# Transformer layer: gated-linear and latent attention mixers, then gated feed-forward

A Trainium2 kernel in Tile, and a series of changes to it. Each change is traced through the code, then its result is given.

The kernel runs one transformer layer on 512 tokens of width 2048: linear-attention and latent-attention mixers, an output projection, and a gated feed-forward with normalisations between them. Weights stream by DMA into ring tiles; the scalar engine rounds each to a float32r high part, the vector engine and in places GpSimd form the low part, and three matmuls per product accumulate in PSUM. The gate, up and down projections use a seven-product block scheme, whose partial sums build up in PSUM banks and in SBUF accumulators. One software pipeline walks the list `items`, running the `pre_`, `tops` and `post` entries of each index around that item's matmuls. Recorded tile accesses order the engines, and pool slots such as the 62 of tag `u` limit how far work runs ahead.

## The inputs

The reference program's inputs, by name, type and shape:

~~~text
x: float32 [1, 512, 2048]
positions: int32 [1, 512]
attn_pre_norm: float32 [1, 2048]
w_in: float32 [1, 2048, 4688]
gla_gate_w2: float32 [1, 16, 256]
gla_gate_b: float32 [1, 256]
gla_out_norm: float32 [1, 128]
hgrn_lb_logits: float32 [1, 512]
hgrn_out_norm: float32 [1, 128]
mla_q_norm: float32 [1, 512]
mla_wq_b: float32 [1, 512, 1536]
mla_kv_norm: float32 [1, 512]
mla_wkv_b: float32 [1, 512, 2048]
mla_out_norm: float32 [1, 1024]
w_out: float32 [1, 2048, 2048]
attn_post_norm: float32 [1, 2048]
ffn_pre_norm: float32 [1, 2048]
w_gate: float32 [1, 2048, 5632]
w_up: float32 [1, 2048, 5632]
w_down: float32 [1, 5632, 2048]
ffn_post_norm: float32 [1, 2048]
~~~

## The kernel

This version passes the check below. Parts that the changes do not touch are left out, as marked.

~~~python
from contextlib import ExitStack
import numpy as np
import concourse.bass as bass
import concourse.tile as tile
from concourse import mybir
F32 = mybir.dt.float32
F32R = mybir.dt.float32r
I32 = mybir.dt.int32
U8 = mybir.dt.uint8
AF = mybir.ActivationFunctionType
ALU = mybir.AluOpType
PSUM = bass.MemoryType.PSUM
P = 128
S = 512
D = 2048
KT = D // P
DFF = 5632
FT = DFF // P
EPS = 1e-6
NTT = S // P
NU = 62
NMIX = 15
NR = 3
NEA = 8
NPRE = 24
NUNIT = FT
LOGEXP = "natural_log_exp_and_others"
NPOOL = 16
NWARM = 8
LEVELS = (64, 32, 16, 8, 4, 2, 1)
O_GQ, O_GK, O_GV, O_GLOW, O_GOUT = 0, 256, 512, 1024, 1040
O_HQ, O_HF, O_HI, O_HOUT = 1552, 2064, 2576, 3088
O_QC, O_KVC, O_KPE = 3600, 4112, 4624
C_PRE, C_POST, C_FFN = 0, 16, 32
C_MQ, C_MKV, C_MO = 48, 52, 56
C_GO, C_HO, C_LB, C_GB = 64, 65, 66, 70
C_INVF, C_SGN = 72, 73
NCC = 74
TWO_PI = 2.0 * np.pi
M23 = float(1.5 * 2 ** 23)
M34 = float(1.5 * 2 ** 34)
def _bits12(v):
    m, e = np.frexp(v)
    return float(np.ldexp(np.floor(m * 4096.0), e - 12))
CW1 = _bits12(TWO_PI)
CW2 = _bits12(TWO_PI - CW1)
CW3 = float(np.float32(TWO_PI - CW1 - CW2))
class Net:
    def __init__(self, tc, t, out):
        self.tc = tc
        self.nc = tc.nc
        self.t = t
        self.out = out
        self.uid = 0
    def nm(self, s):
        self.uid += 1
        return f"{s}{self.uid}"
    def u(self, dt=F32):
        return self.U.tile([P, 512], dt, tag="u", name=self.nm("u"))
    def mx(self, dt=F32):
        return self.M.tile([P, 512], dt, tag="m", name=self.nm("m"))
    def sm(self, n=4, dt=F32):
        return self.C.tile([P, 8], dt, tag="small", name=self.nm("sm"), bufs=20)[:, :n]
    def acc(self):
        return self.PA.tile([P, 512], F32, tag="acc", name=self.nm("acc"))
    def aux(self):
        return self.PX.tile([P, 512], F32, tag="aux", name=self.nm("aux"))
    def hp(self, off=40000):
        return self.tc.high_priority(off)
    def wload(self, src, n=1024):
        st = self.R.tile([P, 1024], F32, tag="ws", name=self.nm("ws"), bufs=NR)[:, :n]
        self.nc.sync.dma_start(st, src)
        return st
    def whi(self, st, n=1024):
        h = self.R.tile([P, 1024], F32R, tag="wh", name=self.nm("wh"), bufs=NR)[:, :n]
        self.nc.scalar.activation(h, st, AF.Copy)
        return h
    def wlo(self, st, h, n=1024, pool=0):
        nc = self.nc
        lo = self.R.tile([P, 1024], F32R, tag="wl", name=self.nm("wl"), bufs=NR)[:, :n]
        d = n - pool
        nc.vector.tensor_tensor(lo[:, :d], st[:, :d], h[:, :d], op=ALU.subtract)
        if pool:
            nc.gpsimd.tensor_tensor(lo[:, d:], st[:, d:], h[:, d:], op=ALU.subtract)
        return lo
    def wsplit(self, src, n=1024):
        with self.hp():
            st = self.wload(src, n)
            h = self.whi(st, n)
            return h, self.wlo(st, h, n)
    def mm3(self, ps, ah, al, bh, bl, start, stop):
        mm = self.nc.tensor.matmul
        mm(ps, lhsT=ah, rhs=bh, start=start, stop=False)
        mm(ps, lhsT=ah, rhs=bl, start=False, stop=False)
        mm(ps, lhsT=al, rhs=bh, start=False, stop=stop)
    def split(self, src, hi=None, lo=None, alloc=None):
        alloc = alloc or self.u
        hi = alloc(F32R) if hi is None else hi
        lo = alloc(F32R) if lo is None else lo
        self.nc.scalar.activation(hi, src, AF.Copy)
        self.nc.vector.tensor_tensor(lo, src, hi, op=ALU.subtract)
        return hi, lo
    def gemm_fm(self, w, blk, xs, evac, ps=None):
        nk = len(xs)
        ps = ps or [self.acc(), self.acc()]
        for kc in range(nk // 4):
            wh, wl = self.wsplit(w[blk, kc])
            for k4 in range(4):
                k = kc * 4 + k4
                xh, xl = xs[k]
                for c in range(2):
                    sl = slice(k4 * 256 + c * P, k4 * 256 + (c + 1) * P)
                    self.mm3(ps[c], wh[:, sl], wl[:, sl], xh, xl, k == 0, k == nk - 1)
        with self.hp():
            for c in range(2):
                evac(c, ps[c])
    def gemm_tm(self, w, blk, xs, evac):
        nk = len(xs)
        ps = [self.acc() for _ in range(NTT)]
        for kc in range(nk // 2):
            wh, wl = self.wsplit(w[blk, kc])
            for k2 in range(2):
                k = kc * 2 + k2
                xh, xl = xs[k]
                ws = slice(k2 * 512, (k2 + 1) * 512)
                for tt in range(NTT):
                    ts = slice(tt * P, (tt + 1) * P)
                    self.mm3(ps[tt], xh[:, ts], xl[:, ts], wh[:, ws], wl[:, ws],
                             k == 0, k == nk - 1)
        with self.hp():
            for tt in range(NTT):
                evac(tt, ps[tt])
    def rstd(self, ss, n, cols, eng=None):
        nc = self.nc
        eng = eng or nc.vector
        v = self.sm(cols)
        nc.vector.tensor_scalar(v, ss, 1.0 / n, EPS, op0=ALU.mult, op1=ALU.add)
        ii = self.sm(cols, I32)
        nc.vector.tensor_scalar(ii, v.bitcast(I32), 1, None, op0=ALU.logical_shift_right)
        y = self.sm(cols)
        nc.vector.tensor_scalar(y.bitcast(I32), ii, -1.0, 1597463007.0,
                                op0=ALU.mult, op1=ALU.add)
        w = self.sm(cols)
        eng.tensor_scalar(v, v, -0.5, None, op0=ALU.mult)
        for _ in range(3):
            eng.tensor_tensor(w, y, y, op=ALU.mult)
            eng.tensor_tensor(w, w, v, op=ALU.mult)
            if eng is nc.vector:
                eng.scalar_tensor_tensor(y, w, 1.5, y, op0=ALU.add, op1=ALU.mult)
            else:
                eng.tensor_scalar(w, w, 1.5, None, op0=ALU.add)
                eng.tensor_tensor(y, y, w, op=ALU.mult)
        return y
    def colsum(self, sqs, ps=None):
        ps = self.aux()[:, :NTT] if ps is None else ps
        for tt in range(NTT):
            for i, sq in enumerate(sqs):
                self.nc.tensor.matmul(ps[:, tt:tt + 1], lhsT=sq[:, tt * P:(tt + 1) * P],
                                      rhs=self.one, start=i == 0, stop=i == len(sqs) - 1)
        return ps
    def bcast(self, r):
        ps = self.aux()
        for tt in range(NTT):
            self.nc.tensor.matmul(ps[:, tt * P:(tt + 1) * P],
                                  lhsT=r[:, tt:tt + 1].broadcast_to([P, P]),
                                  rhs=self.ident, start=True, stop=True)
        return ps
    def colrms(self, sqs, n):
        return self.rstd(self.colsum(sqs), n, NTT)
    def run(self, ctx):
        tc, nc, t = self.tc, self.nc, self.t
        E = ctx.enter_context
        self.C = E(tc.tile_pool(name="cst", bufs=1))
        self.R = E(tc.tile_pool(name="ring", bufs=1))
        self.U = E(tc.tile_pool(name="uni", bufs=NU))
        self.PA = E(tc.tile_pool(name="pacc", bufs=4, space=PSUM))
        self.PX = E(tc.tile_pool(name="paux", bufs=4, space=PSUM))
        nc.scalar.preload_act_table_set(LOGEXP)
        self.consts()
        with tc.tile_pool(name="mix", bufs=NMIX) as self.M:
            c = lambda shape, dt, name: self.M.tile(shape, dt, name=name, bufs=1)
            self.rmask = c([P, 512], F32, "rmask")
            self.causal = c([P, 640], F32, "causal")
            self.w2 = c([P, 256], F32, "w2")
            self.rbx = c([P, 512], F32, "rbx")
# ... lines 186 to 188 left out
        with tc.tile_pool(name="ec", bufs=1, reuse_waits="tile") as self.EC:
            self.wout()
    def consts(self):
        nc, t = self.nc, self.t
        c = lambda shape, dt, name: self.C.tile(shape, dt, name=name)
        self.col = c([P, NCC], F32, "col")
        with self.hp():
            nc.sync.dma_start(self.col, t["cols"])
        self.ident = c([P, P], F32, "ident")
        self.one = c([P, 1], F32, "one")
        nc.gpsimd.memset(self.one, 1.0)
        self.lmask = c([P, 7 * 64], U8, "lmask")
    def g(self, i):
        return self.col[:, i:i + 1]
# ... lines 203 to 218 left out
    def wfirst(self, src):
        nc = self.nc
        r = [self.R.tile([P, 1024], dt, tag=tag, name=self.nm(tag), bufs=NR)
# ... lines 222 to 233 left out
    def first_blocks(self, w, evac):
# ... lines 235 to 242 left out
        for kc in range(KT // 4):
            for b in range(2):
                if kc == 0 and b == 0:
                    wh, wl = self.wfirst(w[b, kc])
                else:
                    wh, wl = self.wsplit(w[b, kc])
                if b == 1 and kc < 3:
                    for k in range(kc * 4 + 4, kc * 4 + 8):
                        self.load_xk(k)
# ... lines 252 to 258 left out
        self.rx = self.C.tile([P, NTT], F32, name="rx")
# ... lines 260 to 271 left out
    def mixer(self):
        nc, t = self.nc, self.t
        wf, wt = t["wf"], t["wt"]
        def scaled(dst, fn=None, mul=None):
            def ev(c, ps):
                o = self.u()
                dst.append(o)
                if mul is None:
                    nc.vector.tensor_tensor(o, ps, self.rbx, op=ALU.mult)
                else:
                    nc.vector.scalar_tensor_tensor(o, ps, mul, self.rbx,
                                                   op0=ALU.mult, op1=ALU.mult)
                if fn is not None:
                    nc.scalar.activation(o, o, fn)
            return ev
        def tokmaj(dst, fn=AF.Copy):
            def ev(tt, ps):
                o = self.u()
                dst.append(o)
                nc.scalar.activation(o, ps, fn, scale=self.rx[:, tt:tt + 1])
            return ev
# ... lines 293 to 301 left out
        def hgrn(h):
            k, b = self.hgrn_prep(h, hf[h])
            yield
            yield from self.gla_group(hq[h], k, b, 1.0, [(hi, h, 0, P, 4 + h)], done)
        def gla(p):
            b = self.gla_prep(p, kpe)
            yield
            yield from self.gla_group(gq[p], gk[p], b, 1.0 / 16.0,
                                      [(gv, 2 * p, 0, 64, 2 * p),
                                       (gv, 2 * p + 1, 64, 128, 2 * p + 1)], done)
        def weave(*gens):
            gens = list(gens)
            while gens:
                for g in list(gens):
                    if next(g, 0) == 0:
                        gens.remove(g)
# ... lines 318 to 345 left out
        def finish():
            for idx, o, r in done:
                sg = gates[2 + idx // 4]
                hs = slice(idx % 4 * P, (idx % 4 + 1) * P)
                for c in range(NTT):
                    cs = slice(c * P, (c + 1) * P)
                    nc.vector.scalar_tensor_tensor(o[:, cs], o[:, cs], r[:, c:c + 1],
                                                   sg[c][:, hs], op0=ALU.mult, op1=ALU.mult)
                y[idx] = o
# ... lines 355 to 361 left out
    def prep_lb(self):
        nc = self.nc
        lg = self.col[:, C_LB:C_LB + 4]
        c = lambda n: self.C.tile([P, 4], F32, name=n)
# ... lines 366 to 377 left out
    def softlog(self, src, bias=0.0):
        nc = self.nc
        l = self.mx()
        nc.scalar.activation(l, src, AF.Abs, bias=bias)
        nc.scalar.activation(l, l, AF.Exp, scale=-1.0)
        nc.scalar.activation(l, l, AF.Ln, bias=1.0)
        return l
    def scan(self, lg):
        b = self.mx()
        self.nc.vector.tensor_tensor_scan(b, self.rmask, lg, 0.0, op0=ALU.mult, op1=ALU.add)
        return b
    def hgrn_prep(self, h, x):
        nc = self.nc
        l = self.softlog(x)
        nc.vector.scalar_tensor_tensor(x, x, 0.0, l, op0=ALU.min, op1=ALU.subtract)
        nc.vector.tensor_scalar(x, x, self.lbc[:, h:h + 1], None, op0=ALU.add)
        l2 = self.softlog(x, self.lbn[:, h:h + 1])
        nc.vector.scalar_tensor_tensor(l, x, self.lba[:, h:h + 1], l2, op0=ALU.max, op1=ALU.add)
        b = self.scan(l)
        nc.scalar.activation(x, l, AF.Exp)
        nc.vector.tensor_scalar(x, x, -1.0, 1.0, op0=ALU.mult, op1=ALU.add)
        return x, b
# ... lines 400 to 412 left out
    def gla_prep(self, p, low):
        nc = self.nc
        ps = self.aux()
        nc.tensor.matmul(ps, lhsT=self.w2[64:80, p * P:(p + 1) * P], rhs=low[64:80, :],
                         start=True, stop=True)
        z = self.mx()
        nc.scalar.activation(z, ps, AF.Identity, bias=self.g(C_GB + p))
        l = self.softlog(z)
        nc.vector.scalar_tensor_tensor(z, z, 0.0, l, op0=ALU.min, op1=ALU.subtract)
        return self.scan(z)
    def gla_group(self, q, k, b, esc, heads, done):
# ... lines 424 to 426 left out
        A = []
# ... lines 428 to 440 left out
        for li, s in enumerate(LEVELS):
# ... lines 442 to 455 left out
            if li < 2:
                nc.gpsimd.tensor_tensor(kt, k, d, op=ALU.mult)
            elif s > 1:
                nc.gpsimd.tensor_tensor(v3(kt)[:, :, 0, :], v3(k)[:, :, 0, :], dv[:, :, 0, :],
                                        op=ALU.mult)
# ... lines 461 to 476 left out
            else:
                qt = self.M.tile([P, 256], F32, tag="qt", name=self.nm("qt"), bufs=4)
# ... lines 479 to 545 left out
    def rope_tables(self):
# ... lines 547 to 549 left out
        V = nc.vector
# ... lines 551 to 567 left out
    def rope(self, x, p1, y):
        nc = self.nc
        xs = self.mx()
        for b in range(0, p1, 64):
            nc.scalar.copy(xs[b:b + 32], x[b + 32:b + 64])
            nc.scalar.copy(xs[b + 32:b + 64], x[b:b + 32])
        nc.gpsimd.tensor_tensor(xs[:p1], xs[:p1], self.sinT[:p1], op=ALU.mult)
        nc.vector.tensor_tensor(y[:p1], x[:p1], self.cosT[:p1], op=ALU.mult)
        nc.vector.tensor_tensor(y[:p1], y[:p1], xs[:p1], op=ALU.add)
    def rope_k(self, low):
        nc = self.nc
        y = self.mx()
        self.rope(low, 64, y)
        nc.scalar.copy(y[64:128], y[0:64])
        self.split(y, self.kph, self.kpl)
# ... lines 583 to 595 left out
    def mla(self, qn, kvn, y):
# ... lines 597 to 605 left out
                def ev_v(tt, ps):
                    o = self.u()
                    nc.scalar.copy(o, ps)
                    v.append(o)
# ... lines 610 to 670 left out
        def transp(s, nk):
            pt = self.aux()
            for c in range(0, nk, P):
                nc.tensor.transpose(pt[:, c:c + P], s[:, c:c + P], self.ident)
            pT = self.mx()
            nc.scalar.copy(pT[:, :nk], pt[:, :nk])
            return pT
# ... lines 678 to 707 left out
        NUN = 8 * NTT
        for i in range(NUN + 3):
            if i < NUN:
                su[i] = scores(i // NTT, i % NTT)
            if i % NTT == 1 and i // NTT + 2 < 8:
                stage = prep(i // NTT + 2)
                next(stage)
# ... lines 715 to 728 left out
    def wout_chunk(self, y, b, kc, ps, ts=slice(0, S)):
        wh, wl = self.wsplit(self.t["wo"][b, kc])
        for k4 in range(4):
            k = kc * 4 + k4
            yh, yl = y[k]
            for c in range(2):
                sl = slice(k4 * 256 + c * P, k4 * 256 + (c + 1) * P)
                self.mm3(ps[c][:, ts], wh[:, sl], wl[:, sl], yh[:, ts], yl[:, ts],
                         k % 8 == 0, k % 8 == 7)
# ... lines 738 to 755 left out
    def wout(self):
# ... lines 757 to 759 left out
        with ExitStack() as ea:
            self.M = ea.enter_context(tc.tile_pool(name="ea", bufs=NEA, reuse_waits="tile"))
# ... lines 762 to 772 left out
    def ev(self):
        return self.EC.tile([P, 256], F32, tag="ev", name=self.nm("ev"), bufs=5)
    def gv(self):
        return self.EC.tile([P, 512], F32, tag="g", name=self.nm("g"), bufs=4)
    def bridge(self, q01, ea):
        tc, nc, t, y = self.tc, self.nc, self.t, self.y
        H = (slice(0, 256), slice(256, 512))
        tt_ = nc.vector.tensor_tensor
        x2d, hd, pcd = t["x2d"], t["hd"], t["pcd"]
        ss = self.C.tile([P, 16], F32, name="ss2")
# ... lines 783 to 785 left out
        hq = lambda: self.M.tile([P, 256], F32, tag="hq", name=self.nm("hq"), bufs=12)
        rm = [self.EC.tile([P, 256], F32, name=f"rm{i}") for i in range(2)]
        r2 = [self.EC.tile([P, 256], F32, name=f"r2{i}") for i in range(2)]
        def at(d, i, f, *args):
            d.setdefault(i, []).append((f, args))
        def ocolsum():
            rs["o"] = self.colsum([self.ssum])
        def orstd():
            rs["o"] = self.rstd(rs["o"], 1024, NTT)
        def obcast():
            rs["o"] = self.bcast(rs["o"])
        def ocopy():
            self.rbm = self.u()
            nc.scalar.copy(self.rbm, rs["o"])
        def ofix(k):
            m, q = self.ms[k], q01[k // 2][k % 2]
            nc.gpsimd.tensor_tensor(q, q, self.rbm, op=ALU.mult)
            nc.gpsimd.tensor_tensor(m, m, q, op=ALU.add)
            sq = mss if k == 0 else q
            nc.scalar.activation(sq, m, AF.Square)
            if k:
                nc.gpsimd.tensor_tensor(mss, mss, sq, op=ALU.add)
# ... lines 808 to 836 left out
        def colsum(hf):
            p = self.aux()
            for i in range(2):
                tt = 2 * hf + i
                ws = [mss[:, tt * P:(tt + 1) * P]]
                ws += [q[:, i * P:(i + 1) * P] for q in sqs[7, hf]]
                for j, wq in enumerate(ws):
                    nc.tensor.matmul(p[:, i:i + 1], lhsT=wq, rhs=self.one,
                                     start=j == 0, stop=j == len(ws) - 1)
            rs[hf] = p[:, :2]
        def rstd(hf):
            rs[hf] = self.rstd(rs[hf], D, 2)
        def bcast(hf):
            p = self.aux()
            for i in range(2):
                nc.tensor.matmul(p[:, i * P:(i + 1) * P],
                                 lhsT=rs[hf][:, i:i + 1].broadcast_to([P, P]),
                                 rhs=self.ident, start=True, stop=True)
            rs[hf] = p[:, :256]
        def rcopy(dst, hf):
            nc.scalar.copy(dst[hf], rs[hf])
        xr = {}
        def xload(hf, k):
            xr[k] = hq()
            nc.sync.dma_start(xr[k], t["xT"][k][:, H[hf]])
        def xk(hf, k):
            m, x = self.ms[k][:, H[hf]], xr.pop(k)
            nc.vector.scalar_tensor_tensor(m, m, self.g(C_POST + k), rm[hf],
                                           op0=ALU.mult, op1=ALU.mult)
            nc.gpsimd.tensor_tensor(m, x, m, op=ALU.add)
        trp = {}
        def tr(kq, tt):
            p = trp[kq, tt] = self.aux()
            for k4 in range(4):
                nc.tensor.transpose(p[:, k4 * P:(k4 + 1) * P],
                                    self.ms[kq * 4 + k4][:, tt * P:(tt + 1) * P], self.ident)
        def trout(kq, tt):
            p = trp.pop((kq, tt))
            o, q = self.mx(), self.mx()
            nc.scalar.copy(o, p)
            nc.sync.dma_start(x2d[tt, kq], o)
            nc.scalar.activation(q, o, AF.Square, accum_out=ss[:, 4 * tt + kq:4 * tt + kq + 1])
        def rstd2(hf):
            r = self.sm(2)
            nc.vector.reduce_sum(r, ss[:, 8 * hf:8 * hf + 8].rearrange("p (t k) -> p t k", t=2),
                                 axis=mybir.AxisListType.X)
            rs[hf] = self.rstd(r, D, 2)
        A = {n: [None] * 8 for n in ("A11", "A12", "A22", "S1", "S2", "S3", "S4")}
        def asplit(n, k, x):
            a = A[n][k] = self.u(F32R)
            nc.scalar.activation(a[:, :256], x, AF.Copy)
            at(pre_, cur[0] + 1, tt_, a[:, 256:], x, a[:, :256], ALU.subtract)
        def uk(hf, k):
            m = self.ms[k][:, H[hf]]
            nc.vector.scalar_tensor_tensor(m, m, self.g(C_FFN + k), r2[hf],
                                           op0=ALU.mult, op1=ALU.mult)
            if hf == 0:
                asplit(("A11", "A12")[k // 8], k % 8, m)
        sv = {}
        def spair(k, part):
            a11, a21 = (self.ms[k][:, h] for h in H)
            a12, a22 = (self.ms[k + 8][:, h] for h in H)
            if part == 0:
# ... lines 900 to 903 left out
                tt_(s2, s1, a11, op=ALU.subtract)
                asplit("S1", k, s1)
                sv[k] = s2
            else:
# ... lines 908 to 915 left out
        def tmp():
            return self.EB.tile([P, 1024], F32, tag="wt", name=self.nm("wt"), bufs=4)
        def tdiff(u, o, a, b):
            d = un[u]
            d[o] = tmp()
            tt_(d[o], d[a], d[b], op=ALU.subtract)
        def early(u, n):
            if n < 3:
                un[u][SRC[n]] = self.wload(wgu[u, n - 1])
            elif n == 6:
                tdiff(u, "t2", "22", "t1")
            elif n == 7:
                tdiff(u, "t3", "22", "12")
            elif n == 3:
                tdiff(u, "t4", "t2", "21")
        def raws(u):
# ... lines 932 to 934 left out
            for q in (2, 3):
                st = self.EB.tile([P, 1024], F32, tag="wsx", name=self.nm("wsx"), bufs=3)
# ... lines 937 to 943 left out
        SRC = {1: "11", 2: "21", 6: "t2", 7: "t3", 5: "t1", 3: "22", 4: "t4"}
        KIND = {1: "A11", 2: "A12", 3: "S4", 4: "A22", 5: "S1", 6: "S2", 7: "S3"}
        def prod(u, n, pre):
            def f(wh, wl):
                cnt[0] += 1
                p = (self.acc if pre or cnt[0] % 2 else self.aux)()[:, :256]
                for k in range(8):
                    a, c = A[KIND[n]][k], slice(k * P, (k + 1) * P)
                    self.mm3(p, wh[:, c], wl[:, c], a[:, :256], a[:, 256:], k == 0, k == 7)
                un[u][n] = p
            return f
        def pevac(u, n, pre):
            d = un[u]
            p = d.pop(n)
            if n == 1:
                d["p1"] = self.ev()
                nc.scalar.copy(d["p1"], p)
                if pre:
                    nc.sync.dma_start(pcd[u, 0], d["p1"])
            elif n == 2:
                if pre:
                    tt_(d["p1"], p, d["p1"], op=ALU.add)
                    nc.sync.dma_start(pcd[u, 1], d["p1"])
                else:
                    d["g"] = self.gv()
                    tt_(d["g"][:, :256], p, d["p1"], op=ALU.add)
            elif n == 6:
                d["u2"] = self.ev()
                tt_(d["u2"], p, d["p1"], op=ALU.add)
            elif n == 7:
                d["u3"] = self.ev()
                tt_(d["u3"], p, d["u2"], op=ALU.add)
            elif n == 5:
                d["v"] = self.gv()
                tt_(d["v"][:, :256], p, d["u2"], op=ALU.add)
                tt_(d["v"][:, 256:], p, d["u3"], op=ALU.add)
            elif n == 3:
                tt_(d["v"][:, :256], p, d["v"][:, :256], op=ALU.add)
            else:
                tt_(d["g"][:, 256:], d["u3"], p, op=ALU.subtract)
                nc.scalar.activation(d["g"], d["g"], AF.Silu)
        def hout(u):
            d = un[u]
            tt_(d["v"], d["v"], d["g"], op=ALU.mult)
            nc.sync.dma_start(hd[u], d["v"])
            un[u] = None
        items = [(lambda b=b, kc=kc: self.wload(t["wo"][b, kc]), wout_mm(b, kc, hf), 256)
                 for hf in range(2) for b in range(2, 8) for kc in range(4)]
        NB = 24
# ... lines 993 to 1039 left out
                    at(tops, i - 1, tdiff, u, "t1", "12", "11")
                at(tops, i, early, u, n)
                items.append((lambda u=u, n=n: un[u][SRC[n]], prod(u, n, False), 0))
                at(pre_, i + 1, pevac, u, n, False)
            at(pre_, i + 2, hout, u)
        self.down_items(items, pre_, post, tops, at)
        srcs, his, los = [], [], []
        nt = 0
        for i in range(len(items) + 2):
            cur[0] = i
            n = min(i + 3, len(items))
            while len(srcs) < n:
                srcs.append(items[len(srcs)][0]())
            while len(his) < n:
                his.append(self.whi(srcs[len(his)]))
            for f, args in sorted(pre_.get(i, ()), key=lambda v: v[0] is not rcopy):
                f(*args)
            if i + 5 == npre:
                nt = npre - 2
                ea.close()
                self.EB = ea.enter_context(tc.tile_pool(name="eb", bufs=1, reuse_waits="tile"))
            while nt and nt <= i + 3:
                for f, args in tops.get(nt, ()):
                    f(*args)
                nt += 1
            while len(los) < n:
                j = len(los)
                los.append(self.wlo(srcs[j], his[j], 1024, items[j][2] if j > NPOOL else 0))
            if i < len(items):
                items[i][1](his[i], los[i])
                his[i] = los[i] = srcs[i] = None
            for f, args in post.get(i, ()):
                f(*args)
    def down_items(self, items, pre_, post, tops, at):
        nc, t = self.nc, self.t
        base = len(items)
        duos = [NPRE + 4 * d for d in range((FT - NPRE) // 4)] + [4 * d for d in range(NPRE // 4)]
        chunks = [duos[i:i + 2] for i in range(0, len(duos), 2)]
        nchunk = len(chunks)
        S, raw, W = {}, {}, {}
        acc = {}
        bank = {}
        gr, x2, ssc = {}, {}, {}
        D, G = nc.vector, nc.gpsimd
        def sload(d):
            r = raw[d] = {}
            for n, e, hs in (("11", 0, 0), ("21", 0, 256), ("22", 1, 256), ("12", 1, 0)):
                r[n] = self.u()
                nc.sync.dma_start(
                    r[n].rearrange("p (k s) -> p k s", k=2),
                    t["hd"][d + e:d + 4:2].rearrange("k p s -> p k s")[:, :, hs:hs + 256])
        def ssum13(d):
            r = raw[d]
            r["S1"] = self.u()
            G.tensor_tensor(r["S1"], r["21"], r["22"], op=ALU.add)
            G.tensor_tensor(r["21"], r["11"], r["21"], op=ALU.subtract)
            r["S3"] = r.pop("21")
        def ssum2(d):
            r = raw[d]
            G.tensor_tensor(r["11"], r["S1"], r["11"], op=ALU.subtract)
            r["S2"] = r.pop("11")
        def ssum4(d):
            r = raw[d]
            G.tensor_tensor(r["S2"], r["12"], r["S2"], op=ALU.subtract)
            r["S4"] = r.pop("S2")
        KEY = {"A11": "11", "A12": "12", "A22": "22", "S1": "S1", "S2": "S2", "S3": "S3",
               "S4": "S4"}
        def conv(d, kind):
            src = raw[d][KEY[kind]]
            S[d, kind] = self.split(src)
        ORDER = (1, 5, 6, 3, 7, 4, 2)
        KIND = {1: "A11", 2: "A12", 3: "S4", 4: "A22", 5: "S1", 6: "S2", 7: "S3"}
        SRC = {1: "11", 2: "21", 3: "22", 4: "t4", 5: "t1", 6: "t2", 7: "t3"}
        ROW = {"11": (0, 0), "12": (0, 1), "21": (1, 0), "22": (1, 1)}
        TAG = {"11": "wt", "21": "wt", "12": "wsx", "22": "ws"}
        def wtile(tag):
            if tag == "ws":
                return self.R.tile([P, 1024], F32, tag="ws", name=self.nm("ws"), bufs=NR)
            return self.EB.tile([P, 1024], F32, tag=tag, name=self.nm(tag),
                                bufs={"wt": 4, "wsx": 3}[tag])
        def load(c, p, d, q):
            st = W[c, p, d, q] = wtile(TAG[q])
            nc.sync.dma_start(st, t["wd"][p, duos.index(d), ROW[q][0] * 2 + ROW[q][1]])
        def tsum(c, p, d, n):
            w = lambda q: W[c, p, d, q]
            if n == 5:
                o = w("11") if len(chunks[c]) > 1 else wtile("wt")
                D.tensor_tensor(o, w("12"), w("11"), op=ALU.subtract)
                W[c, p, d, "t1"] = o
            elif n == 6:
                o = w("11")
                D.tensor_tensor(o, w("22"), w("t1"), op=ALU.subtract)
                W[c, p, d, "t2"] = o
            elif n == 7:
                G.tensor_tensor(w("12"), w("22"), w("12"), op=ALU.subtract)
                W[c, p, d, "t3"] = w("12")
            else:
                D.tensor_tensor(w("t2"), w("21"), w("t2"), op=ALU.subtract)
                W[c, p, d, "t4"] = w("t2")
        def prod(c, p, n, d):
            def f(wh, wl):
                if (c, p, n) == (0, 0, 1) and d == chunks[0][0]:
                    bank["X"] = [self.acc(), self.acc()]
                    bank["Z"] = [self.acc(), self.acc()]
                if c == 0 and n == 2 and d == chunks[0][0]:
                    bank[p] = [self.aux(), self.aux()]
                ps = bank["X" if n in (1, 6, 7) else p if n == 2 else "Z"]
                hi, lo = S[d, KIND[n]]
                first = d == chunks[c][0] and (n in (1, 5, 4) or (n == 2 and c == 0))
                last = d == chunks[c][-1]
                for tt in range(2):
                    for j in range(2):
                        a = slice(j * 256 + tt * P, j * 256 + (tt + 1) * P)
                        w = slice(j * 512, (j + 1) * 512)
                        mm = lambda l, r, st, sp: nc.tensor.matmul(
                            ps[tt], lhsT=l[:, a], rhs=r[:, w], start=st, stop=sp,
                            skip_group_check=True)
                        mm(hi, wh, first and j == 0, False)
                        mm(hi, wl, False, False)
                        mm(lo, wh, False, last and j == 1)
            return f
        EV = {1: ("C11",), 5: ("C22",), 6: ("C12",), 3: ("C12",), 7: ("C22", "C21"), 4: ("C21",)}
        def evac(c, p, n):
            ps = bank["X" if n in (1, 6, 7) else "Z"]
            for name in EV[n]:
                for tt in range(2):
                    a = acc.get((p, name, tt))
                    if a is None:
                        a = acc[p, name, tt] = self.u()
                        nc.scalar.copy(a, ps[tt])
                    elif p and n != 7:
                        g = self.gv()
                        nc.scalar.copy(g, ps[tt])
                        G.tensor_tensor(a, a, g, op=ALU.add)
                    else:
                        D.tensor_tensor(a, ps[tt], a, op=ALU.add)
        def tail_loads():
            for i in range(4):
                gr[i] = self.u()
                nc.sync.dma_start(gr[i], t["grow"][:, i * 512:(i + 1) * 512].broadcast_to([P, 512]))
            for tt in (2, 3, 0, 1):
                for cc in range(4):
                    x2[tt, cc] = self.u()
                    nc.sync.dma_start(x2[tt, cc], t["x2d"][tt, cc])
        def stat(p, name, tt, eng=None):
            f = acc[p, name, tt]
            row, col = int(name[1]) - 1, int(name[2]) - 1
            tok, cc = 2 * row + tt, 2 * col + p
            if tok not in ssc:
                ssc[tok] = self.C.tile([P, 4], F32, name=f"ssc{tok}")
            if name == "C11":
                D.tensor_tensor(f, bank[p][tt], f, op=ALU.add)
            sq = self.gv()
            nc.scalar.activation(sq, f, AF.Square, accum_out=ssc[tok][:, cc:cc + 1])
            (eng or G).tensor_tensor(f, f, gr[cc], op=ALU.mult)
        def final(tok):
            ss = self.sm(1)
            D.reduce_sum(ss, ssc[tok], axis=mybir.AxisListType.X)
            r = self.rstd(ss, D_, 1)
            row, tt = tok // 2, tok % 2
            for cc in range(4):
                f = acc[cc % 2, f"C{row + 1}{cc // 2 + 1}", tt]
                D.scalar_tensor_tensor(f, f, r, x2[tok, cc], op0=ALU.mult, op1=ALU.add)
                nc.sync.dma_start(self.out[tok * P:(tok + 1) * P, cc * 512:(cc + 1) * 512], f)
        D_ = 2048
        for d in chunks[0]:
            at(pre_, base - 16, sload, d)
        steps = {"A11": -10, "S1": -7, "S2": -4, "S4": 0, "S3": 2, "A22": 5, "A12": 8}
        for k, d in enumerate(chunks[0]):
            at(pre_, base - 13 + k, ssum13, d)
            at(pre_, base - 8 + k, ssum2, d)
            at(pre_, base - 2 + k, ssum4, d)
            for kind, o in steps.items():
                at(pre_, base + o + k, conv, d, kind)
        for c, ds in enumerate(chunks):
            nd = len(ds)
            for p in range(2):
                b0 = len(items)
                lead = {"11": -6, "12": -5, "22": -4, "21": 1}
                if b0 == base:
                    lead = {"11": -4, "12": -3, "22": -2, "21": 1}
                for q, o in lead.items():
                    for k, d in enumerate(ds):
                        at(pre_, b0 + o + k, load, c, p, d, q)
                for o, n in enumerate(ORDER):
                    for k, d in enumerate(ds):
                        i = len(items)
                        if n in (5, 6, 4):
                            at(tops, i, tsum, c, p, d, n)
                        elif n == 7:
                            at(tops, i - 2, tsum, c, p, d, n)
                        items.append((lambda c=c, p=p, d=d, n=n: W[c, p, d, SRC[n]],
                                      prod(c, p, n, d), 0))
                    if n in EV:
                        at(pre_, len(items), evac, c, p, n)
                if c + 1 < nchunk:
                    nx = chunks[c + 1]
                    for k, d in enumerate(nx):
                        if p == 0:
                            at(pre_, b0 + 2 + k, sload, d)
                            at(pre_, b0 + 8 + 2 * k, ssum13, d)
                        else:
                            at(pre_, b0 + 2 + k, ssum2, d)
                            at(pre_, b0 + 6 + k, ssum4, d)
                            for o, n in enumerate(ORDER):
                                at(pre_, b0 + 2 * o + k, conv, d, KIND[n])
        end = len(items)
        at(pre_, end - 15, tail_loads)
        done = {0: ("C12", "C22", "C21", "C11")}
        for k, name in enumerate(done[0]):
            for tt in range(2):
                at(pre_, end - 6 + k, stat, 0, name, tt)
        for name, o in (("C12", -2), ("C22", -1), ("C21", 0)):
            for tt in range(2):
                at(pre_, end + o, stat, 1, name, tt)
        for tok in (2, 3):
            at(pre_, end, final, tok)
        for tt in range(2):
            at(pre_, end + 1, stat, 1, "C11", tt, D)
        for tok in (0, 1):
            at(pre_, end + 1, final, tok)
def _fm(w, cols=None):
    if cols is not None:
        w = w[:, cols]
    k, n = w.shape
    return np.ascontiguousarray(
        w.reshape(k // 512, 4, P, n // 256, 256).transpose(3, 0, 2, 1, 4)
    ).reshape(n // 256, k // 512, P, 1024)
def _tm(w, cols):
    w = w[:, cols]
    k, n = w.shape
    return np.ascontiguousarray(
        w.reshape(k // 256, 2, P, n // 512, 512).transpose(3, 0, 2, 1, 4)
    ).reshape(n // 512, k // 256, P, 1024)
def _r(a, n):
    return np.arange(a, a + n)
def _layout(i):
    f = {k: np.asarray(v) for k, v in i.items()}
    a = {}
    a["xT"] = np.ascontiguousarray(
        f["x"][0].T).reshape(KT, P, S)
    w = f["w_in"][0]
    a["wf"] = _fm(w, np.concatenate([
        _r(O_HF, 512), _r(O_HQ, 512), _r(O_GK, 256), _r(O_GQ, 256),
        _r(O_QC, 512), _r(O_KVC, 512)]))
    a["wt"] = _tm(w, np.concatenate([_r(O_HI, 512), _r(O_GV, 512), _r(O_GOUT, 512),
                                     _r(O_HOUT, 512)]))
    a["w80"] = np.ascontiguousarray(
        w[:, np.concatenate([_r(O_KPE, 64), _r(O_GLOW, 16)])]
        .reshape(2, 8, P, 80).transpose(0, 2, 1, 3)).reshape(2, P, 640)
    q = f["mla_wq_b"][0]
    kv = f["mla_wkv_b"][0]
    a["wqr"] = np.ascontiguousarray(
        q[:, np.concatenate([_r(192 * h + 128, 64) for h in range(8)])]
        .reshape(4, P, 4, P).transpose(2, 1, 0, 3)).reshape(4, P, 512)
    a["wqk"] = _fm(np.concatenate(
        [m[:, c] for h in range(8) for m, c in ((q, _r(192 * h, 128)), (kv, _r(256 * h, 128)))],
        axis=1))
    a["wkvv"] = _tm(kv, np.concatenate([_r(256 * h + 128, 128) for h in range(8)]))
    a["wo"] = _fm(f["w_out"][0])
    a["wgu"] = np.ascontiguousarray(np.stack([f["w_gate"][0], f["w_up"][0]])
                                    .reshape(2, 2, 8, P, FT, P).transpose(4, 0, 1, 3, 2, 5)
                                    ).reshape(FT, 4, P, 1024)
    order = [NPRE + 4 * d for d in range((FT - NPRE) // 4)] + [4 * d for d in range(NPRE // 4)]
    a["wd"] = np.ascontiguousarray(
        f["w_down"][0].reshape(FT // 4, 2, 2, P, 2, 2, 512)[[k // 4 for k in order]]
        .transpose(5, 0, 2, 4, 3, 1, 6)).reshape(2, FT // 4, 4, P, 1024)
    a["w2"] = np.ascontiguousarray(f["gla_gate_w2"][0])
    a["pos"] = np.ascontiguousarray(f["positions"].reshape(1, S))
    a["grow"] = np.ascontiguousarray(f["ffn_post_norm"].reshape(1, D))
    T = lambda n: f[n][0].reshape(-1, P).T
    invf = np.float32(10000.0) ** (-np.arange(0, 64, 2, dtype=np.float32) / np.float32(64.0))
    sgn = np.where(np.arange(P) % 64 < 32, -1.0, 1.0).astype(np.float32)
    a["cols"] = np.ascontiguousarray(np.concatenate([
        T("attn_pre_norm"), T("attn_post_norm"), T("ffn_pre_norm"), T("mla_q_norm"),
        T("mla_kv_norm"), T("mla_out_norm"), T("gla_out_norm"), T("hgrn_out_norm"),
        T("hgrn_lb_logits"), T("gla_gate_b"), np.tile(invf, 4)[:, None], sgn[:, None]], axis=1))
    a["ident"] = np.eye(P, dtype=np.float32)
    j = np.arange(P)[:, None]
    ii = np.arange(64)[None, :]
    a["lmask"] = np.concatenate(
        [((j // (2 * s) == ii // s) & (j % (2 * s) < s)).astype(np.int32) for s in LEVELS], axis=1)
    a["rmask"] = np.ascontiguousarray(np.broadcast_to(
        (np.arange(S) % P != 0).astype(np.float32), (P, S)))
    a["causal"] = np.where(np.arange(640)[None, :] - 384 <= j, 0.0, -1e30).astype(np.float32)
    return a
def kernel(**inputs):
    import concourse.bacc as bacc
    from concourse.bass_utils import run_bass_kernel_spmd
    arrays = _layout(inputs)
    nc = bacc.Bacc("TRN2", target_bir_lowering=False, num_devices=1)
    t = {n: nc.dram_tensor(n + "_in", v.shape, mybir.dt.from_np(v.dtype),
                           kind="ExternalInput").ap() for n, v in arrays.items()}
    for n, shape in (("x2d", (4, 4, P, 512)), ("hd", (FT, P, 512)), ("pcd", (NPRE, 2, P, 256))):
        t[n] = nc.dram_tensor(n, shape, F32, kind="Internal").ap()
    out = nc.dram_tensor("out_y", (S, D), F32, kind="ExternalOutput").ap()
    with tile.TileContext(nc, schedule_with_timeline_sim=True) as tc, ExitStack() as ctx:
        Net(tc, t, out).run(ctx)
    r = run_bass_kernel_spmd(nc, [{n + "_in": v for n, v in arrays.items()}], core_ids=[0])
    return r.results[0]["out_y"].reshape(1, S, D)
~~~

## The check

Each version is built for the chip and then run in the instruction-level simulator with its race detector on. The run must end, and the outputs must be finite and agree with the reference within bounds. A version can fail by a data race (a PSUM bank conflict among them), a semaphore race, a deadlock, NaN or inf, wrong values, a read of memory that it has not written, or a refusal by the build. The simulator fills memory that was never written with NaN and refuses most reads of bytes that still belong to an earlier tile. Tile gives a tile its slot at its first write; tiles of one tag take their slots in the order in which the code first writes them, while other ready work may be reordered; a deadlock over slots is found when the kernel is built.

## Change 1, to the kernel above

~~~diff
--- before.py
+++ after.py
@@ -1167,7 +1167,7 @@
                     if a is None:
                         a = acc[p, name, tt] = self.u()
                         nc.scalar.copy(a, ps[tt])
-                    elif p and n != 7:
+                    elif n != 7:
                         g = self.gv()
                         nc.scalar.copy(g, ps[tt])
                         G.tensor_tensor(a, a, g, op=ALU.add)
~~~

In `evac`, first-half (`p == 0`) sums other than product 7 now go through a `gv()` tile copied on the scalar engine and added on GpSimd. Two things are to be checked: whether each added `g` tile finds one of four slots released by earlier `g` tiles in write order, and whether the copy from `ps[tt]` completes before the next `start` matmul overwrites bank `X` or `Z`.

Each added `g` tile is written by `nc.scalar.copy(g, ps[tt])` and read once, by `G.tensor_tensor(a, a, g, op=ALU.add)`. At `p == 0` chunk 0 writes four, for products 3 and 4 with two `tt` each; every later chunk writes ten, for products 1, 5, 6, 3 and 4. The tag has `bufs=4`, so a fifth copy waits for the first add. That add needs only its own `g` and an accumulator already holding a `u` slot, so no later `g` tile is needed to free an earlier one.

The loop runs the `pre_` entries of an index before its item. With two duos and first item `b0`, the added copies read bank `X` at `b0+2` and `b0+6`; product 6 adds to it at `b0+4`, product 7 at `b0+8`, and the next start comes at `b0+14`. Bank `Z` is copied at `b0+4`, `b0+8` and `b0+12`, and its next starts are at `b0+10` and `b0+16`. Each read precedes the next write in code order, and the tracked dependency becomes a wait. GpSimd touches SBUF only, as the Trainium skill's PSUM page requires.

Verdict: it passes the check.

Result: the version passed the check.

## Change 2, on top of change 1

~~~diff
--- before.py
+++ after.py
@@ -1237,12 +1237,15 @@
                     for k, d in enumerate(nx):
                         if p == 0:
                             at(pre_, b0 + 2 + k, sload, d)
-                            at(pre_, b0 + 8 + 2 * k, ssum13, d)
+                            at(pre_, b0 + 6 + 2 * k, ssum13, d)
+                            at(pre_, b0 + 7 + 2 * k, conv, d, "A11")
+                            at(pre_, b0 + 10 + 2 * k, conv, d, "S1")
                         else:
-                            at(pre_, b0 + 2 + k, ssum2, d)
-                            at(pre_, b0 + 6 + k, ssum4, d)
+                            at(pre_, b0 + k, ssum2, d)
+                            at(pre_, b0 + 5 + k, ssum4, d)
                             for o, n in enumerate(ORDER):
-                                at(pre_, b0 + 2 * o + k, conv, d, KIND[n])
+                                if n not in (1, 5):
+                                    at(pre_, b0 + 2 * o + k, conv, d, KIND[n])
         end = len(items)
         at(pre_, end - 15, tail_loads)
         done = {0: ("C12", "C22", "C21", "C11")}
~~~

The next chunk's `A11` and `S1` splits move into the current chunk's `p == 0` pass, and `ssum13`, `ssum2` and `ssum4` run earlier. Two things are to be checked: whether every `conv` reads its `raw[d]` tile after the sum producing it and before `ssum2` or `ssum4` overwrites it, and whether the 62 `u` slots cover the longer-lived splits in write order.

Let `b0` be the first item of the `p == 0` pass. For the next chunk `sload` stands at `b0+2+k`, `ssum13` at `b0+6+2k`, the `A11` split at `b0+7+2k` and the `S1` split at `b0+10+2k`. The second pass begins at `b0+14`: `ssum2` overwrites `r["11"]` at `b0+14+k`, the `S2` split stands at `b0+18+k`, `ssum4` overwrites that tile at `b0+19+k`, and the `S4` split follows at `b0+20+k`. For k of 0 and 1 every split lies after its sum and before the overwrite, and tracked accesses turn that order into waits.

At `b0` of chunks 1 to 3, 28 current splits and 16 accumulators hold 44 `u` slots. `sload` adds 8, `ssum13` 2, and the `A11` and `S1` splits 4 each: 62 at `b0+12`, equal to `NU`. The next `u` write is the `S2` split. Before it in code order, `ssum2` frees two raw `S1` tiles and products 1 and 5 free eight splits. Chunk 0 has eight accumulators fewer in its first pass, and chunk 4 prepares one duo.

Verdict: it passes the check.

Result: the version passed the check.

## Change 3, on top of change 2

~~~diff
--- before.py
+++ after.py
@@ -1167,7 +1167,7 @@
                     if a is None:
                         a = acc[p, name, tt] = self.u()
                         nc.scalar.copy(a, ps[tt])
-                    elif n != 7:
+                    elif p and n != 7:
                         g = self.gv()
                         nc.scalar.copy(g, ps[tt])
                         G.tensor_tensor(a, a, g, op=ALU.add)
~~~

In `evac`, first-half (`p == 0`) sums again add `ps[tt]` into the accumulator directly on the vector engine, leaving the `gv()` route to `p == 1`. Two things are to be checked: whether the vector add finishes reading bank `X` or `Z` before the next `start` matmul writes it, and whether `u` slots for the earlier `conv` splits still free in write order.

At `p == 0`, once `a` exists, the branch taken is `D.tensor_tensor(a, ps[tt], a, op=ALU.add)`, with one input in PSUM and one in SBUF; the Trainium skill's PSUM page allows a vector instruction one PSUM input. Take a two-duo pass starting at item `b0`. `evac` reads `X` at `b0+2`, `b0+6` and `b0+10`, and the next start on `X` is product 1 at `b0+14`. It reads `Z` at `b0+4`, `b0+8` and `b0+12`, and the starts after the last two are product 4 at `b0+10` and product 5 at `b0+16`. `pre_` entries are emitted before the item of their index, so each start, like the accumulating matmuls of products 6, 3 and 7 in between, is recorded after the add and waits for it.

The vector add allocates no tile, since `a` comes from `acc`. In chunks 1 to 3 the `u` count is 28 current splits, 16 accumulators, 10 raw tiles and 8 early splits: 62 at `b0+12`, within `NU = 62`. The next allocation, an `S2` split at `b0+18`, follows `ssum2` and products 1 and 5 of the second pass, which release ten tiles. Those releases need earlier bank adds, and no add needs a new `u` slot.

Verdict: it passes the check.

Result: the version passed the check.
